# Reordered start of the up-projection's Strassen–Winograd pipeline on ScalarE and VectorE (`hidden_up`)

A Trainium2 kernel in raw Bass, reviewed for correctness before it was run.

## The reference

~~~python
import math
import jax, jax.numpy as jnp
from jax import lax
import numpy as np
D_MODEL = 1024
BATCH = 1
SEQ = 1024
DEPTH = 1
DEC_BATCH = 8
DEC_SEQ = 4
PAST_LEN = 4096
PAGE_SIZE = 128
MIX_ATTN = D_MODEL // 2
N_HEADS = 8
HEAD_DIM = MIX_ATTN // N_HEADS
N_KV_HEADS = 2
GROUP = N_HEADS // N_KV_HEADS
CONV_CH = D_MODEL - MIX_ATTN
CONV_W = 31
CMP_BLOCK = 32
CMP_STRIDE = 16
CMP_HID = 2 * HEAD_DIM
SLC_BLOCK = 64
TOP_K = 16
WINDOW = 512
Q_BLOCK = 128
D_FF = 4 * D_MODEL
PLE_DIM = 256
Q_COLS = N_HEADS * HEAD_DIM
KV_COLS = 2 * N_KV_HEADS * HEAD_DIM
GATE_COLS = 3 * N_HEADS
CONV_COLS = 2 * CONV_CH
N_IN = Q_COLS + 3 * KV_COLS + GATE_COLS + CONV_COLS
EPS = 1e-6
NEG = -1e30
FORCE_BONUS = 1e4
kernel_name = "nsa_conformer_parallel_heads_step"
F32 = jnp.float32
def rmsnorm(x, g):
    xf = x.astype(F32)
    y = xf * lax.rsqrt(jnp.mean(xf * xf, -1, keepdims=True) + EPS)
    return (y * g.astype(F32)).astype(x.dtype)
def layernorm(x, g, b):
    xf = x.astype(F32)
    mu = jnp.mean(xf, -1, keepdims=True)
    xc = xf - mu
    y = xc * lax.rsqrt(jnp.mean(xc * xc, -1, keepdims=True) + EPS)
    return (y * g.astype(F32) + b.astype(F32)).astype(x.dtype)
def alibi_slopes():
    s = 2.0 ** (-8.0 * np.arange(1, N_HEADS + 1) / N_HEADS)
    return jnp.asarray(s, F32).reshape(N_KV_HEADS, GROUP)
def masked_softmax(s, mask):
    s = jnp.where(mask, s, NEG)
    e = jnp.where(mask, jnp.exp(s - jnp.max(s, -1, keepdims=True)), 0.0)
    return e / jnp.maximum(jnp.sum(e, -1, keepdims=True), 1e-30)
def compress(kv, w1, w2, pe):
    B, T = kv.shape[:2]
    n_chunk = T // CMP_STRIDE
    c = kv[:, :n_chunk * CMP_STRIDE].reshape(B, n_chunk, CMP_STRIDE, 2, N_KV_HEADS, HEAD_DIM).astype(F32)
    lo = jnp.einsum('bnjchd,cjde->bnche', c, w1[:, :CMP_STRIDE])
    hi = jnp.einsum('bnjchd,cjde->bnche', c, w1[:, CMP_STRIDE:])
    pe_term = jnp.einsum('cjd,cjde->ce', pe, w1)
    pre = lo[:, :-1] + hi[:, 1:] + pe_term[:, None, :]
    return jnp.einsum('bnche,ced->bnchd', jax.nn.gelu(pre), w2).astype(F32)
def nsa_core(q, qpos, gates, cmp_kv, fetch, n_sel, win_kv, win_pos):
    B, Tq = q.shape[:2]
    slopes = alibi_slopes()[:, :, None, None]
    qg = q.reshape(B, Tq, N_KV_HEADS, GROUP, HEAD_DIM).astype(F32) * (HEAD_DIM ** -0.5)
    n_cmp = cmp_kv.shape[1]
    cmp_end = jnp.arange(n_cmp) * CMP_STRIDE + (CMP_BLOCK - 1)
    d_c = qpos[:, None] - cmp_end[None, :]
    s = jnp.einsum('btkgd,bnkd->bkgtn', qg, cmp_kv[:, :, 0]) - slopes * d_c.astype(F32)
    p_cmp = masked_softmax(s, d_c >= 0)
    o_cmp = jnp.einsum('bkgtn,bnkd->btkgd', p_cmp, cmp_kv[:, :, 1])
    ci = jnp.arange(n_cmp)[:, None] * CMP_STRIDE
    sj = jnp.arange(n_sel)[None, :] * SLC_BLOCK
    cover = ((ci + CMP_BLOCK > sj) & (ci < sj + SLC_BLOCK)).astype(F32)
    imp = jnp.einsum('bkgtn,nj->bktj', p_cmp, cover)
    jj = jnp.arange(n_sel)[None, :]
    cur = (qpos // SLC_BLOCK)[:, None]
    forced = (jj == 0) | (jj == cur) | (jj == cur - 1)
    score = jnp.where(jj * SLC_BLOCK <= qpos[:, None], imp, -1.0) + jnp.where(forced, FORCE_BONUS, 0.0)
    _, idx = lax.top_k(score, min(TOP_K, n_sel))
    sel = fetch(idx)
    kpos = idx[..., None] * SLC_BLOCK + jnp.arange(SLC_BLOCK)
    d_s = (qpos[:, None, None] - kpos).reshape(B, N_KV_HEADS, 1, Tq, -1)
    ksel = sel[..., 0, :].reshape(B, N_KV_HEADS, Tq, -1, HEAD_DIM).astype(F32)
    vsel = sel[..., 1, :].reshape(B, N_KV_HEADS, Tq, -1, HEAD_DIM).astype(F32)
    s = jnp.einsum('btkgd,bktmd->bkgtm', qg, ksel) - slopes * d_s.astype(F32)
    p = masked_softmax(s, d_s >= 0)
    o_slc = jnp.einsum('bkgtm,bktmd->btkgd', p, vsel)
    d_w = qpos[:, None] - win_pos[None, :]
    mask_w = (d_w >= 0) & (d_w < WINDOW) & (win_pos[None, :] >= 0)
    s = jnp.einsum('btkgd,bskd->bkgts', qg, win_kv[:, :, 0].astype(F32)) - slopes * d_w.astype(F32)
    p = masked_softmax(s, mask_w)
    o_win = jnp.einsum('bkgts,bskd->btkgd', p, win_kv[:, :, 1].astype(F32))
    g = gates.reshape(B, Tq, 3, N_KV_HEADS, GROUP, 1)
    o = g[:, :, 0] * o_cmp + g[:, :, 1] * o_slc + g[:, :, 2] * o_win
    return o.reshape(B, Tq, MIX_ATTN).astype(q.dtype)
def mixer_inputs(x, g, w_in):
    B, T = x.shape[:2]
    proj = rmsnorm(x, g) @ w_in
    cuts = [int(c) for c in np.cumsum([Q_COLS, KV_COLS, KV_COLS, KV_COLS, GATE_COLS])]
    q, kc, ks, kw, gt, cv = jnp.split(proj, cuts, axis=-1)
    kv = lambda a: a.reshape(B, T, 2, N_KV_HEADS, HEAD_DIM)
    gates = jax.nn.sigmoid(gt.astype(F32)).reshape(B, T, 3, N_HEADS)
    a, b = jnp.split(cv, 2, axis=-1)
    u = a * jax.nn.sigmoid(b)
    return q.reshape(B, T, N_HEADS, HEAD_DIM), kv(kc), kv(ks), kv(kw), gates, u
def conv_tail(hist, conv_w, conv_b, ln_g, ln_b):
    y = lax.conv_general_dilated(hist, conv_w[:, None, :].astype(hist.dtype), (1,), 'VALID',
                                 dimension_numbers=('NWC', 'WIO', 'NWC'),
                                 feature_group_count=CONV_CH) + conv_b
    y = layernorm(y, ln_g, ln_b)
    return y * jax.nn.sigmoid(y)
def layer_tail(x, mix, w_out, g_mlp, w_up, w_down, g_ple, w_ple, w_ple_gate, p):
    x = x + mix @ w_out
    x = x + jnp.square(jax.nn.relu(rmsnorm(x, g_mlp) @ w_up)) @ w_down
    x = x + (p @ w_ple) * jax.nn.sigmoid(rmsnorm(x, g_ple) @ w_ple_gate)
    return x
def nsa_prompt(q, kv_cmp, kv_slc, kv_win, gates, w1, w2, pe):
    B, T = q.shape[:2]
    cmp = compress(kv_cmp, w1, w2, pe)
    n_sel = T // SLC_BLOCK
    blocks = kv_slc.reshape(B, n_sel, SLC_BLOCK, 2, N_KV_HEADS, HEAD_DIM)
    bi = jnp.arange(B)[:, None, None, None]
    hi = jnp.arange(N_KV_HEADS)[None, :, None, None]
    fetch = lambda idx: blocks[bi, idx, :, :, hi, :]
    win_pad = jnp.pad(kv_win, ((0, 0), (WINDOW, 0), (0, 0), (0, 0), (0, 0)))
    def q_block(qs):
        qpos = qs + jnp.arange(Q_BLOCK)
        return nsa_core(lax.dynamic_slice_in_dim(q, qs, Q_BLOCK, 1), qpos,
                        lax.dynamic_slice_in_dim(gates, qs, Q_BLOCK, 1), cmp, fetch, n_sel,
                        lax.dynamic_slice_in_dim(win_pad, qs, WINDOW + Q_BLOCK, 1),
                        qs - WINDOW + jnp.arange(WINDOW + Q_BLOCK))
    out = lax.map(q_block, jnp.arange(T // Q_BLOCK, dtype=jnp.int32) * Q_BLOCK)
    return out.transpose(1, 0, 2, 3).reshape(B, T, MIX_ATTN)
def nsa_sample(q, kv_cmp, kv_slc, kv_win, gates, cache_cmp, cache_slc, cache_win, page_table, w1, w2, pe):
    DB, Tq = q.shape[:2]
    n_pages = page_table.shape[1]
    past_len = n_pages * PAGE_SIZE
    past_cmp = cache_cmp[page_table].reshape(DB, past_len, 2, N_KV_HEADS, HEAD_DIM)
    cmp = compress(jnp.concatenate([past_cmp, kv_cmp.astype(past_cmp.dtype)], 1), w1, w2, pe)
    nb_past = past_len // SLC_BLOCK
    nb_new = -(-Tq // SLC_BLOCK)
    n_sel = nb_past + nb_new
    bpp = PAGE_SIZE // SLC_BLOCK
    pool = cache_slc.reshape(-1, bpp, SLC_BLOCK, 2, N_KV_HEADS, HEAD_DIM)
    new_blocks = jnp.pad(kv_slc, ((0, 0), (0, nb_new * SLC_BLOCK - Tq), (0, 0), (0, 0), (0, 0)))
    new_blocks = new_blocks.reshape(DB, nb_new, SLC_BLOCK, 2, N_KV_HEADS, HEAD_DIM)
    bi = jnp.arange(DB)[:, None, None, None]
    hi = jnp.arange(N_KV_HEADS)[None, :, None, None]
    def fetch(idx):
        pj = jnp.minimum(idx, nb_past - 1)
        page = page_table[bi, pj // bpp]
        past = pool[page, pj % bpp, :, :, hi, :]
        new = new_blocks[bi, jnp.clip(idx - nb_past, 0, nb_new - 1), :, :, hi, :]
        return jnp.where((idx < nb_past)[..., None, None, None], past, new.astype(past.dtype))
    win_buf = cache_win.shape[1]
    win_all = jnp.concatenate([cache_win, kv_win.astype(cache_win.dtype)], 1)
    win_pos = past_len - win_buf + jnp.arange(win_buf + Tq)
    qpos = past_len + jnp.arange(Tq)
    out = nsa_core(q, qpos, gates, cmp, fetch, n_sel, win_all, win_pos)
    return out, win_all[:, -win_buf:]
def setup_inputs(seed: int = 0) -> dict:
    key = jax.random.key(seed)
    ks = jax.random.split(key, 32)
    nrm = lambda k, shape, scale: jax.random.normal(k, shape, F32) * scale
    n_pages = PAST_LEN // PAGE_SIZE
    used = DEC_BATCH * n_pages
    n_pool = used + max(1, used // 4)
    win_buf = min(WINDOW, PAST_LEN)
    page_table = jax.random.permutation(ks[0], n_pool)[:used].reshape(DEC_BATCH, n_pages).astype(jnp.int32)
    return {
        "x_prompt": nrm(ks[1], (BATCH, SEQ, D_MODEL), 1.0),
        "x_sample": nrm(ks[2], (DEC_BATCH, DEC_SEQ, D_MODEL), 1.0),
        "p_prompt": nrm(ks[3], (DEPTH, BATCH, SEQ, PLE_DIM), 1.0),
        "p_sample": nrm(ks[4], (DEPTH, DEC_BATCH, DEC_SEQ, PLE_DIM), 1.0),
        "cache_cmp_kv": nrm(ks[5], (DEPTH, n_pool, PAGE_SIZE, 2, N_KV_HEADS, HEAD_DIM), 1.0),
        "cache_slc_kv": nrm(ks[6], (DEPTH, n_pool, PAGE_SIZE, 2, N_KV_HEADS, HEAD_DIM), 1.0),
        "cache_win_kv": nrm(ks[7], (DEPTH, DEC_BATCH, win_buf, 2, N_KV_HEADS, HEAD_DIM), 1.0),
        "state_conv": nrm(ks[8], (DEPTH, DEC_BATCH, CONV_W - 1, CONV_CH), 0.5),
        "page_table": page_table,
        "g_attn": 1.0 + nrm(ks[9], (DEPTH, D_MODEL), 0.05),
        "w_in": nrm(ks[10], (DEPTH, D_MODEL, N_IN), D_MODEL ** -0.5),
        "w_cmp1": nrm(ks[11], (DEPTH, 2, CMP_BLOCK, HEAD_DIM, CMP_HID), (CMP_BLOCK * HEAD_DIM) ** -0.5),
        "w_cmp2": nrm(ks[12], (DEPTH, 2, CMP_HID, HEAD_DIM), CMP_HID ** -0.5),
        "pe_cmp": nrm(ks[13], (DEPTH, 2, CMP_BLOCK, HEAD_DIM), 0.1),
        "conv_w": nrm(ks[14], (DEPTH, CONV_W, CONV_CH), CONV_W ** -0.5),
        "conv_b": nrm(ks[15], (DEPTH, CONV_CH), 0.01),
        "ln_conv_g": 1.0 + nrm(ks[16], (DEPTH, CONV_CH), 0.05),
        "ln_conv_b": nrm(ks[17], (DEPTH, CONV_CH), 0.01),
        "w_out": nrm(ks[18], (DEPTH, D_MODEL, D_MODEL), D_MODEL ** -0.5),
        "g_mlp": 1.0 + nrm(ks[19], (DEPTH, D_MODEL), 0.05),
        "w_up": nrm(ks[20], (DEPTH, D_MODEL, D_FF), D_MODEL ** -0.5),
        "w_down": nrm(ks[21], (DEPTH, D_FF, D_MODEL), D_FF ** -0.5),
        "g_ple": 1.0 + nrm(ks[22], (DEPTH, D_MODEL), 0.05),
        "w_ple": nrm(ks[23], (DEPTH, PLE_DIM, D_MODEL), PLE_DIM ** -0.5),
        "w_ple_gate": nrm(ks[24], (DEPTH, D_MODEL, D_MODEL), D_MODEL ** -0.5),
        "g_final": 1.0 + nrm(ks[25], (D_MODEL,), 0.05),
    }
def reference(x_prompt, x_sample, p_prompt, p_sample, cache_cmp_kv, cache_slc_kv, cache_win_kv,
              state_conv, page_table, g_attn, w_in, w_cmp1, w_cmp2, pe_cmp, conv_w, conv_b,
              ln_conv_g, ln_conv_b, w_out, g_mlp, w_up, w_down, g_ple, w_ple, w_ple_gate, g_final):
    win_buf = cache_win_kv.shape[2]
    xp, xs = x_prompt, x_sample
    pc, psl, pw, pcv, sc, ssl, sw, scv = [], [], [], [], [], [], [], []
    for i in range(DEPTH):
        q, kc, ksl, kw, gt, u = mixer_inputs(xp, g_attn[i], w_in[i])
        attn = nsa_prompt(q, kc, ksl, kw, gt, w_cmp1[i], w_cmp2[i], pe_cmp[i])
        hist = jnp.pad(u, ((0, 0), (CONV_W - 1, 0), (0, 0)))
        conv = conv_tail(hist, conv_w[i], conv_b[i], ln_conv_g[i], ln_conv_b[i])
        xp = layer_tail(xp, jnp.concatenate([attn, conv], -1), w_out[i], g_mlp[i], w_up[i], w_down[i],
                        g_ple[i], w_ple[i], w_ple_gate[i], p_prompt[i])
        pc.append(kc)
        psl.append(ksl)
        pw.append(jnp.pad(kw, ((0, 0), (win_buf, 0), (0, 0), (0, 0), (0, 0)))[:, -win_buf:])
        pcv.append(hist[:, -(CONV_W - 1):])
        q, kc, ksl, kw, gt, u = mixer_inputs(xs, g_attn[i], w_in[i])
        attn, new_win = nsa_sample(q, kc, ksl, kw, gt, cache_cmp_kv[i], cache_slc_kv[i], cache_win_kv[i],
                                   page_table, w_cmp1[i], w_cmp2[i], pe_cmp[i])
        hist = jnp.concatenate([state_conv[i].astype(u.dtype), u], 1)
        conv = conv_tail(hist, conv_w[i], conv_b[i], ln_conv_g[i], ln_conv_b[i])
        xs = layer_tail(xs, jnp.concatenate([attn, conv], -1), w_out[i], g_mlp[i], w_up[i], w_down[i],
                        g_ple[i], w_ple[i], w_ple_gate[i], p_sample[i])
        sc.append(kc)
        ssl.append(ksl)
        sw.append(new_win)
        scv.append(hist[:, -(CONV_W - 1):])
    y_prompt = rmsnorm(xp, g_final)
    y_sample = rmsnorm(xs, g_final)
    return (y_prompt, y_sample, jnp.stack(pc), jnp.stack(psl), jnp.stack(pw), jnp.stack(pcv),
            jnp.stack(sc), jnp.stack(ssl), jnp.stack(sw), jnp.stack(scv))
_drawn_inputs = setup_inputs
def setup_inputs(seed=0):
    import zlib
    import numpy as np
    out = dict(_drawn_inputs(seed))
    spreads = {}
    factors = {'pe_cmp': 3.042, 'conv_b': 7.129, 'ln_conv_b': 8.0, 'g_ple': 22.639}
    for name, (base, spread) in spreads.items():
        noise = np.random.default_rng([zlib.crc32(name.encode()), seed]).standard_normal(out[name].shape)
        drawn = base * np.exp(spread * noise) if base else spread * noise
        out[name] = __import__('jax').numpy.asarray(drawn.astype(out[name].dtype))
    for name, factor in factors.items():
        out[name] = (out[name] * factor).astype(out[name].dtype)
    return out
~~~

## The kernel before

This version passed the check below.

Parts that the change does not touch are left out, as marked.

~~~python
from contextlib import ExitStack
import concourse.bass as bass
from concourse import mybir
ALU = mybir.AluOpType
ACT = mybir.ActivationFunctionType
AX_X = mybir.AxisListType.X
F32 = mybir.dt.float32
F32R = mybir.dt.float32r
I32 = mybir.dt.int32
ds = bass.ds
P = 128
D = 1024
KT = D // P
T = 1024
QB = T // P
B, NEW = 8, 4
SR = B * NEW
R = T + SR
NCH = 3
CH = R // NCH
PAST, PAGE = 4096, 128
NPG = PAST // PAGE
N_POOL = 320
H, KVH, G, DH = 8, 2, 4, 64
PAIRS = H // KVH
KVC = 2 * KVH * DH
C, CW = 512, 31
CT = C // P
HIST = CW - 1
STRIDE, CBLK = 16, 32
NCS = PAST // STRIDE - 1
NCP = T // STRIDE - 1
SELB = 64
NSEL = PAST // SELB + 1
WIN = 512
FF = 4 * D
PLE = 256
EPS = 1e-6
NEG = -1e30
GRP, ROWS = 4, 32
QSCALE = DH ** -0.5
COL_KV = H * DH
COL_GATE = COL_KV + 3 * KVC
COL_CONV = COL_GATE + 3 * H
# ... lines 45 to 47 left out
class Chip:
# ... lines 49 to 54 left out
    def sem(self, name):
        s = self.nc.alloc_semaphore(name=name)
# ... lines 57 to 66 left out
XT_OFF = 0
RSTD_OFF = 33 * K1
KCS_OFF = RSTD_OFF + 4352
VCS_OFF = KCS_OFF + 8 * K1
SMALL_OFF = VCS_OFF + 8 * K1
AREA = 58 * K1
# ... lines 73 to 162 left out
PROJ_OFF = AREA
U_OFF = PROJ_OFF + 42240
US_OFF = U_OFF + 17376
A_OFF = AREA + 64000
W1_OFF = A_OFF + 2 * 33792
WRAW_OFF = W1_OFF + 16 * K1
REST_OFF = WRAW_OFF + 4096
LATE_OFF = AREA + 149504
VW, VS, VC, KC, KS, KW = range(4, 10)
TILES = [("b", 0), ("a", 0), ("kv", KC), ("b", 1), ("a", 1), ("kv", VC), ("b", 2), ("a", 2), ("kv", VS), ("b", 3), ("a", 3), ("kv", VW),
         ("kv", KS), ("kv", KW), ("q", 0), ("q", 1), ("q", 2), ("q", 3), ("gate", 0)]
KV_COLUMNS = {KC: 0, VC: 1, KS: 2, VS: 3, KW: 4, VW: 5}
NT = len(TILES)
NR = QB + 1
X_BATCHES = ((0, 1, 2), (3, 4, 5), (6, 7, 8))
X_KEPT_ORDER = (0, 6, 7, 8, 2, 3, 4, 5, 1)
AUX = ([f"xn{r}" for r in range(NR)] + [f"xT{r}" for r in X_KEPT_ORDER[1:]] + ["state", "conv"] + [f"rows{r}" for r in range(NR)])
IN_TILE = {1: ("xT6", "xT7"), 2: ("xT8", "xT2"), 3: ("xT3", "xT4"), 4: ("xT5", "xT1"), 6: ("state",), 12: ("conv",),
           14: ("rows0", "rows1", "rows2"), 15: ("rows3", "rows4", "rows5"), 16: ("rows6", "rows7", "rows8")}
CPAIRS = [(None, 0), (None, 1)] + [(b, cc) for b in range(B) for cc in range(2)]
NPAIR = len(CPAIRS)
NST = 4 * NPAIR
HALF_T = STRIDE // 2
PROMPT_W = 68
NST_PROMPT = 8
SP_QUADS = 6
NORM_PAIR = 3
ROOT_PAIR = NORM_PAIR + 2 * NCH
SCALE_PAIR = ROOT_PAIR + 1
SILU_PAIR = SCALE_PAIR + NCH
TABLE_PAIR = NPAIR - 4
# ... lines 194 to 205 left out
def front(c):
# ... lines 207 to 240 left out
    LATE_A = A_OFF + 33792
# ... lines 242 to 246 left out
    NC = 2 * P
    X_OFF = U_OFF + 32 * K1
# ... lines 249 to 275 left out
    W = Weights(c, "win", WRAW_OFF, split_off=KCS_OFF)
    w_in = a["w_in"].rearrange("o (k p) n -> (o p) k n", p=P)
    g_dram = nc.dram_tensor("gates_sampled", [3, 2, P], F32, kind="Internal").ap()
    q_dram = nc.dram_tensor("q_spill", [P, PAIRS * R], F32, kind="Internal").ap()
    pe_dram = nc.dram_tensor("positions_as_chunks", [CBLK, 2, KVH, DH], F32, kind="Internal").ap()
    c.x_spill = nc.dram_tensor("x_spill", [P, KT * R], F32, kind="Internal").ap()
# ... lines 282 to 321 left out
    with (nc.psum_tensor("ps_ab", [P, 2, 512], F32) as ps_ab,
          nc.psum_tensor("ps_p1", [P, NCH, 512], F32) as ps1, nc.psum_tensor("ps_p0", [P, NCH, 512], F32) as ps0, nc.Block() as block):
# ... lines 324 to 828 left out
        def _(pe):
            NG = 3 * KT
# ... lines 831 to 1056 left out
        def _(dve):
            V_ = nc.vector
# ... lines 1059 to 1420 left out
NQ = NPG // 4
NZ = 2 * (NQ + 1)
QK_ = 4 * P
CLAMP = -1e20
MIX_OFF = AREA + 16896
HIY_OFF = AREA + 59136
S_OFF = AREA + 76032
PT_OFF = S_OFF + 38400
RAW_OFF = AREA + 143616
STAT_OFF = RAW_OFF + 8192
ROWS_FREE = B1_OFF + 8192
S_PLACE = {7: 0, 6: 6912, 5: 13312, 4: 0, 3: 5376, 1: 10880, 0: 13312, 2: 14592}
EARLY = [(i, ch) for i in range(2) for ch in range(len(chunks_of(i)))]
EARLY_PIECES = sum(KVH * len(chunks_of(i)[ch]) for i, ch in EARLY)
EARLY_ORDER = [(i, br, e) for i, ch in EARLY for br, _, _ in chunks_of(i)[ch] for e in range(KVH)]
EARLY_EXPS = 12
RAW_PLACE = (AREA + 8192, RAW_OFF, HIY_OFF, HIY_OFF + 8192, AREA)
def attend(c, ps):
    nc, a = c.nc, c.a
    S = c.S + [c.at(f"S{i}", [P, KVH, width_of(i)], F32, S_OFF + 2 * S_PLACE[i]) for i in range(2, QB)]
# ... lines 1441 to 1444 left out
    LOW = 1e20
    raw = [c.at(f"s_raw{s}", [P, 8, 256], F32, RAW_PLACE[s]) for s in range(5)]
    KT_ = [c.at(f"s_KT{s}", [P, QK_], F32, PT_OFF + 8192 + 2048 * s) for s in range(4)]
# ... lines 1448 to 1479 left out
    UNITS = [(g, i) for g in range(G) for i in range(QB)]
    NU = len(UNITS)
    CHUNKS = [chunks_of(i) for g, i in UNITS]
# ... lines 1483 to 1486 left out
    BLOCKS = [blocks_of(i) for g, i in UNITS]
    groups = [(n, k) for n in range(NU) for k in range(0, len(BLOCKS[n]), 2)]
    NG = len(groups)
    first_group = [next(m for m, (u, k) in enumerate(groups) if u == n) for n in range(NU)] + [NG]
    steps = [[m for m in range(a, min(a + 2, first_group[n + 1]))] for n in range(NU) for a in range(first_group[n], first_group[n + 1], 2)]
    NS = len(steps)
# ... lines 1493 to 1498 left out
    FIRST_QUAD, LAST_QUAD = 4, NS - 11
    START = [FIRST_QUAD + (LAST_QUAD - FIRST_QUAD) * z // (NZ - 1) for z in range(NZ)]
    CHOOSE = [0, START[NQ + 1] - 8]
# ... lines 1502 to 1511 left out
    TURNS, SCORES = [], [("p", n, ch) for n in range(2) for ch in range(len(CHUNKS[n]))]
# ... lines 1513 to 1539 left out
    PIECES = []
# ... lines 1541 to 1553 left out
    W = c.W_out
    c.mix_hi, c.mix_lo = c.sem("mix_hi_ready"), c.sem("mix_lo_ready")
    HALF_DMAS = lambda h: 2 if place(h // 2) == 0 else 8
# ... lines 1557 to 1565 left out
    SCALE_ORDER = [(br, e) for br in (1, 2, 0) for e in range(KVH)]
# ... lines 1567 to 1850 left out
    def on_dve(dve):
        V_ = nc.vector
# ... lines 1853 to 2017 left out
HID_OFF = AREA
ACT_OFF = S_OFF
K_ORDER = tuple(range(PAIRS, KT)) + tuple(range(PAIRS))
SPARE = (3, 7, 3)
# ... lines 2022 to 2029 left out
def rest(c):
    nc = c.nc
    before_attention(c)
    with nc.psum_tensor("ps", [P, 8, 512], F32) as ps, nc.Block() as block:
# ... lines 2034 to 2054 left out
HALF = R // 2
HC = HALF // 2
KH = KT // 2
NP = FF // P // 2
A2_OFF = S_OFF + 33792
Z_OFF = AREA + 16896
# ... lines 2061 to 2119 left out
def out_projection(c, ps):
# ... lines 2121 to 2125 left out
    W = c.W_out
    N = HalfOperands(c, 1, W.free, sq)
# ... lines 2128 to 2171 left out
                if t == 0:
                    pe.wait_ge(c.mix_lo, n + 1)
                for m, (w, x) in enumerate(((W.hi, hi), (W.hi, lo), (W.lo, hi))):
                    for j in range(NCH):
                        mm = nc.tensor.matmul(banks[t % 2][:, j, 0:CH], w[t % 2][:, k, :], x(k)[:, CH * j:CH * j + CH],
                                              start=(n == 0 and m == 0), stop=(n == KT - 1 and m == 2))
                if t == KT - 1 and n == CT - 1:
                    mm.then_inc(c.y_used, 1)
            mm.then_inc(W.done, 1)
    def add_rows(dve, t):
        dve.wait_ge(W.done, t + 1)
        nc.vector.tensor_tensor(three(c.xT[:, t, :]), banks[t % 2][:, :, 0:CH], three(c.xT[:, t, :]), ALU.add).then_inc(W.free, 1)
    def on_dve(dve):
        dve.wait_ge(x_back, 32)
        for t in range(KT - 1):
            add_rows(dve, t)
            N.dve(dve, t)
    c.add_out_rows = add_rows
    return on_sp, on_pool, on_act, on_pe, on_dve
FIRST_PRODUCTS = [(0, "p1"), (0, "p7"), (0, "p2"), (0, "p4"), (1, "p1"), (0, "p5"), (0, "p6"), (0, "p3")]
FIRST_BANKS = (0, 1, 2, 3, 0, 1, 2, 0, 1, 3, 2)
KINDS = ("p1", "p2", "p6", "p7", "p4", "p5", "p3")
PRODUCTS = FIRST_PRODUCTS + [(n, kind) for n in range(1, NP) for kind in KINDS if (n, kind) != (1, "p1")]
AT = {p: s for s, p in enumerate(PRODUCTS)}
NS_UP = len(PRODUCTS)
def hidden_up(c, ps):
    nc, a = c.nc, c.a
    N, before = c.N_out, c.W_out
    up = a["w_up"].rearrange("o (k p) n -> p (o k) n", p=P)
    raw = [c.at(f"up_raw{s}", [P, KT, 2 * P], F32, (RAW_OFF, AREA + 50688)[s]) for s in range(2)]
    w_hi = [c.at(f"up_hi{s}", [P, KH, P], F32R, KCS_OFF + 2048 * s) for s in range(4)]
    w_lo = [c.at(f"up_lo{s}", [P, KH, P], F32R, KCS_OFF + 8192 + 2048 * s) for s in range(4)]
    w_sum = [c.at(f"up_sum{s}", [P, KH, P], F32, KCS_OFF + 8192 + 2048 * s) for s in range(4)]
    cs1, cs2 = c.at("cs1", [P, R], F32, Z_OFF), c.at("cs2", [P, R], F32, Z_OFF + 4224)
    t2_neg = c.at("t2_neg", [P, KH, P], F32, Z_OFF + 8448)
    tmp1 = [c.at(f"tmp1_{s}", [P, HALF], F32, (Z_OFF + 10496, c.dead_off)[s]) for s in range(2)]
    tmp2, tmp7 = [c.at(f"tmp{n}", [P, HALF], F32, Z_OFF + 12608 + 2112 * i) for i, n in enumerate((2, 7))]
    warm_root = c.at("warm_root", [P, 1], F32, AREA - 32)
    c.h_dram = nc.dram_tensor("hidden", [FF // P, P, R], F32, kind="Internal").ap()
    raw_loaded = [c.sem(f"up_raw_loaded{s}") for s in range(2)]
    hi_ready, lo_ready, done = c.sem("up_hi_ready"), c.sem("up_lo_ready"), c.sem("up_done")
    t3, t2_part, t2, t4, t1 = c.sem("t3_made"), c.sem("t2_part"), c.sem("t2_made"), c.sem("t4_made"), c.sem("t1_made")
    p1_kept, p7_kept = c.sem("p1_kept"), c.sem("p7_kept")
    u2, u3, u4 = c.sem("u2_made"), c.sem("u3_made"), c.sem("u4_made")
    c11, c21, c12, c22 = c.sem("c11_made"), c.sem("c21_made"), c.sem("c12_made"), c.sem("c22_made")
    r1, r2, h1, h2 = c.sem("r1_made"), c.sem("r2_made"), c.sem("h1_made"), c.sem("h2_made")
    h_stored = [c.sem("h1_stored"), c.sem("h2_stored")]
    summed, rooted, inverse = c.sem("n1_summed"), c.sem("n1_root"), c.sem("n1_inverse")
    consumed = {"p1": p1_kept, "p2": c11, "p6": u2, "p7": p7_kept, "p4": c21, "p5": u4, "p3": c12}
    def block(n, row, col):
        return raw[n % 2][:].rearrange("p (k e) f -> p k e f", e=2)[:, :, row, P * col:P * col + P]
    def bank_of(s):
        return 2 * (FIRST_BANKS[s] if s < len(FIRST_BANKS) else s % 4)
    def product_before(s):
        return next(x for x in range(s - 1, -1, -1) if bank_of(x) == bank_of(s))
    def region(n, kind):
        bank = bank_of(AT[n, kind])
        return ps[:, bank:bank + 2, 0:HC]
    def two(ap):
        return ap.rearrange("p (j n) -> p j n", n=HC)
    def raw_there(eng, n):
        eng.wait_ge(raw_loaded[n % 2], 16 * (n // 2 + 1))
    def on_sp(sp):
        def pair(n):
            if n == 0:
                sp.wait_ge(before.lo_ready, KT)
            elif n == 1:
                sp.wait_ge(before.done, KT)
            else:
                sp.wait_ge(lo_ready, AT[n - 2, "p3"] + 1)
            sp.dma_start(raw[n % 2][:], up[:, :, 2 * P * n:2 * P * n + 2 * P]).then_inc(raw_loaded[n % 2], 16)
        def store(n, half):
            if n == 0:
                sp.wait_ge((r1, r2)[half], 1)
            else:
                sp.wait_ge((h1, h2)[half], n)
            sp.dma_start(c.h_dram[2 * n + half], (cs1, cs2)[half][:]).then_inc(h_stored[half], 16)
        pair(0)
        pair(1)
        for b in range(B):
            c.store(sp, a["sample_win"][0, b, 0:WIN - NEW], a["cache_win_kv"][0, b, NEW:WIN])
        c.store(sp, a["sample_conv"][0, :, 0:HIST - NEW, :], a["state_conv"][0, :, NEW:HIST, :])
        for n in range(NP - 2):
            pair(n + 2)
            store(n, 0)
            store(n, 1)
        c.store_hidden = store
    def on_pool(pool):
        def low(s):
            n, kind = PRODUCTS[s]
            src = {"p1": lambda: block(n, 0, 0), "p2": lambda: block(n, 1, 0), "p3": lambda: block(n, 1, 1),
                   "p6": lambda: t2_neg[:]}.get(kind, lambda: w_sum[s % 4][:])()
            pool.wait_ge(hi_ready, s + 1)
            nc.gpsimd.tensor_tensor(w_lo[s % 4][:], src, w_hi[s % 4][:].bitcast(F32), ALU.subtract).then_inc(lo_ready, 1)
        def third(n):
            pool.wait_ge(p7_kept, n + 1)
            pool.wait_ge(u2, n + 1)
            after(pool, h_stored[0], 16 * n)
            nc.gpsimd.tensor_tensor(cs1[:, HALF:R], tmp2[:], tmp7[:], ALU.add).then_inc(u3, 1)
        def lower_right(n):
            pool.wait_ge(c12, n + 1)
            nc.gpsimd.tensor_tensor(cs2[:, HALF:R], cs2[:, HALF:R], tmp7[:], ALU.add).then_inc(c22, 1)
        for s in range(3):
            low(s)
        N.pool(pool, KT - 1)
        low(3)
        for s in range(4, NS_UP):
            n, kind = PRODUCTS[s - 4]
            if s == AT[0, "p6"] + 3:
                third(0)
            elif kind == "p7" and n:
                third(n)
            low(s)
            if kind == "p3":
                lower_right(n)
        third(NP - 1)
        c.lower_right = lower_right
    def on_act(act):
        def high(s):
            n, kind = PRODUCTS[s]
            if s >= 4:
                act.wait_ge(done, s - 3)
            elif s < 2:
                act.wait_ge(before.done, KT - 1)
            else:
                act.wait_ge(before.done, KT)
            if kind in ("p1", "p2", "p3"):
                raw_there(act, n)
                src = block(n, int(kind != "p1"), int(kind == "p3"))
            elif kind == "p6":
                act.wait_ge(t2, n + 1)
                src = t2_neg[:]
            else:
                act.wait_ge({"p7": t3, "p4": t4, "p5": t1}[kind], n + 1)
                src = w_sum[s % 4][:]
            nc.scalar.activation(w_hi[s % 4][:], src, ACT.Copy).then_inc(hi_ready, 1)
        def keep_p1(n):
            act.wait_ge(done, AT[n, "p1"] + 1)
            after(act, u2, n - 1)
            after(act, c11, n - 1)
            nc.scalar.activation(two(tmp1[n % 2][:]), region(n, "p1"), ACT.Copy).then_inc(p1_kept, 1)
        def keep_p7(n):
            act.wait_ge(done, AT[n, "p7"] + 1)
            after(act, c22, n)
            nc.scalar.activation(two(tmp7[:]), region(n, "p7"), ACT.Copy).then_inc(p7_kept, 1)
        def square(n, half):
            act.wait_ge((r1, r2)[half], n + 1)
            x = (cs1, cs2)[half]
            nc.scalar.activation(x[:], x[:], ACT.Square).then_inc((h1, h2)[half], 1)
        def s1_part(m):
            nc.scalar.activation(N.s1[2][:, m, :], N.x(2 * m, 1), ACT.Copy, scale=N.g(2 * m)).then_inc(N.s1_part, 1)
        def operand_high(ops, made, ready, m):
            act.wait_ge(made, m + 1)
            nc.scalar.activation(ops[0][:, m, :], ops[2][:, m, :], ACT.Copy).then_inc(ready, 1)
        s1_high = lambda m: operand_high(N.s1, N.s1_sum, N.s1_hi, m)
        s2_high = lambda m: operand_high(N.s2, N.s2_sum, N.s2_hi, m)
        s4_high = lambda m: operand_high(N.s4, N.s4_sum, N.s4_hi, m)
        nc.scalar.activation(warm_root[:], c.eps[:], ACT.Sqrt)
        high(0)
        high(1)
        act.wait_ge(c.y_used, 1)
        for m in range(3):
            s1_part(m)
        for m in range(3):
            s1_high(m)
        for m in range(3):
            s2_high(m)
        high(2)
        N.act(act, KT - 1)
        s1_part(3)
        high(3)
        keep_p1(0)
        s1_high(3)
        s2_high(3)
        keep_p7(0)
        high(4)
        high(5)
        high(6)
        act.wait_ge(N.added, KT)
        s4_high(0)
        act.wait_ge(summed, 1)
        act.wait_ge(c.zeroed, 2)
        nc.scalar.activation(three(c.rstd[:]), ps[:, 2:2 + NCH, 0:CH], ACT.Sqrt, bias=c.eps_col[:, 0:1], scale=1.0 / D).then_inc(rooted, 1)
        for m in range(1, KH):
            s4_high(m)
        high(7)
        keep_p1(1)
        high(8)
        high(9)
        high(10)
        for s in range(11, NS_UP):
            n, kind = PRODUCTS[s - 4]
            if kind == "p1":
                keep_p1(n)
            elif kind == "p7":
                keep_p7(n)
            high(s)
            if kind == "p5" and n:
                square(n, 0)
            elif kind == "p2" and n >= 2:
                square(n - 1, 1)
        c.keep_p7, c.square_hidden = keep_p7, square
    def on_pe(pe):
        def product(s, first=None):
            n, kind = PRODUCTS[s]
            bank = bank_of(s)
            ops, c0 = {"p1": (N.a11, 0), "p2": (N.a2, 0), "p4": (N.a2, HALF), "p7": (N.s3, 0), "p5": (N.s1, 0), "p6": (N.s2, 0), "p3": (N.s4, 0)}[kind]
            pe.wait_ge(hi_ready, s + 1)
            for k in range(KH):
                if first is not None:
                    first(k)
                for m in range(2):
                    for j in range(2):
                        nc.tensor.matmul(ps[:, bank + j, 0:HC], w_hi[s % 4][:, k, :], ops[m][:, k, c0 + HC * j:c0 + HC * j + HC],
                                         start=(k == 0 and m == 0), stop=False)
            pe.wait_ge(lo_ready, s + 1)
            for k in range(KH):
                for j in range(2):
                    mm = nc.tensor.matmul(ps[:, bank + j, 0:HC], w_lo[s % 4][:, k, :], ops[0][:, k, c0 + HC * j:c0 + HC * j + HC],
                                          start=False, stop=(k == KH - 1))
            mm.then_inc(done, 1)
        def mean_squares():
            pe.wait_ge(N.added, KT)
            pe.wait_ge(p7_kept, 1)
            pe.wait_ge(c11, 1)
            for j in range(NCH):
                mm = nc.tensor.matmul(ps[:, 2 + j, 0:CH], c.ones[:], c.rstd[:, CH * j:CH * j + CH], start=True, stop=True)
            mm.then_inc(summed, 1)
        pe.wait_ge(before.free, KT - 1)
        pe.wait_ge(N.lo, KT - 1)
        product(0)
        pe.wait_ge(N.s3_lo, KH)
        product(1)
        pe.wait_ge(before.free, KT)
        product(2, lambda k: pe.wait_ge(N.lo, 2 * k + 2))
        pe.wait_ge(c.o_kept, c.n_units)
        product(3)
        mean_squares()
        for s in range(4, NS_UP):
            n, kind = PRODUCTS[product_before(s)]
            if s == 5:
                pe.wait_ge(rooted, 1)
            pe.wait_ge(consumed[kind], n + 1)
            made = {(0, "p5"): N.s1_lo, (0, "p6"): N.s2_lo, (0, "p3"): N.s4_lo}.get(PRODUCTS[s])
            product(s, made and (lambda k: pe.wait_ge(made, k + 1)))
    def on_dve(dve):
        V_ = nc.vector
        def slot(n, kind):
            s = AT[n, kind]
            if s >= 4:
                dve.wait_ge(done, s - 3)
            elif s < 2:
                dve.wait_ge(before.done, KT - 1)
            else:
                dve.wait_ge(before.done, KT)
            return w_sum[s % 4][:]
        def make_t3(n):
            raw_there(dve, n)
            V_.tensor_tensor(slot(n, "p7"), block(n, 1, 1), block(n, 0, 1), ALU.subtract).then_inc(t3, 1)
        def make_t2(n):
            raw_there(dve, n)
            if n:
                dve.wait_ge(lo_ready, AT[n - 1, "p6"] + 1)
            V_.tensor_tensor(t2_neg[:], block(n, 0, 1), block(n, 1, 1), ALU.subtract).then_inc(t2_part, 1)
            dve.wait_ge(t2_part, n + 1)
            V_.tensor_tensor(t2_neg[:], t2_neg[:], block(n, 0, 0), ALU.subtract).then_inc(t2, 1)
        def make_t4(n):
            dve.wait_ge(t2, n + 1)
            V_.tensor_tensor(slot(n, "p4"), block(n, 1, 0), t2_neg[:], ALU.add).then_inc(t4, 1)
        def make_t1(n):
            V_.tensor_tensor(slot(n, "p5"), block(n, 0, 1), block(n, 0, 0), ALU.subtract).then_inc(t1, 1)
        def upper_left(n):
            dve.wait_ge(done, AT[n, "p2"] + 1)
            dve.wait_ge(p1_kept, n + 1)
            after(dve, h_stored[0], 16 * n)
            V_.tensor_tensor(two(cs1[:, 0:HALF]), region(n, "p2"), two(tmp1[n % 2][:]), ALU.add).then_inc(c11, 1)
        def second(n):
            dve.wait_ge(done, AT[n, "p6"] + 1)
            dve.wait_ge(p1_kept, n + 1)
            after(dve, u3, n)
            V_.tensor_tensor(two(tmp2[:]), region(n, "p6"), two(tmp1[n % 2][:]), ALU.add).then_inc(u2, 1)
        def fourth(n):
            dve.wait_ge(done, AT[n, "p5"] + 1)
            dve.wait_ge(u2, n + 1)
            after(dve, h_stored[1], 16 * n)
            V_.tensor_tensor(two(cs2[:, HALF:R]), region(n, "p5"), two(tmp2[:]), ALU.add).then_inc(u4, 1)
        def lower_left(n):
            dve.wait_ge(done, AT[n, "p4"] + 1)
            dve.wait_ge(u3, n + 1)
            V_.tensor_tensor(two(cs1[:, HALF:R]), region(n, "p4"), two(cs1[:, HALF:R]), ALU.add).then_inc(c21, 1)
        def upper_right(n):
            dve.wait_ge(done, AT[n, "p3"] + 1)
            dve.wait_ge(u4, n + 1)
            V_.tensor_tensor(two(cs2[:, 0:HALF]), region(n, "p3"), two(cs2[:, HALF:R]), ALU.add).then_inc(c12, 1)
        def rectify(n, half):
            if half == 0:
                dve.wait_ge(c11, n + 1)
                dve.wait_ge(c21, n + 1)
            else:
                dve.wait_ge(c12, n + 1)
                dve.wait_ge(c22, n + 1)
            x = (cs1, cs2)[half][:]
            V_.scalar_tensor_tensor(out=x, in0=x, scalar=0.0, in1=c.rstd[:] if n else x, op0=ALU.max, op1=ALU.mult).then_inc((r1, r2)[half], 1)
        def s1_sum(m):
            dve.wait_ge(N.s1_part, m + 1)
            x = N.s1[2][:, m, :]
            V_.scalar_tensor_tensor(out=x, in0=N.x(2 * m + 1, 1), scalar=N.g(2 * m + 1), in1=x, op0=ALU.mult, op1=ALU.add).then_inc(N.s1_sum, 1)
        def s2_sum(m):
            dve.wait_ge(N.s1_sum, m + 1)
            V_.scalar_tensor_tensor(out=N.s2[2][:, m, :], in0=N.x(2 * m, 0), scalar=N.g(2 * m), in1=N.s1[2][:, m, :],
                                    op0=ALU.mult, op1=ALU.subtract).then_inc(N.s2_sum, 1)
        def s4_sum(m):
            dve.wait_ge(N.s2_sum, m + 1)
            V_.scalar_tensor_tensor(out=N.s4[2][:, m, :], in0=N.x(2 * m + 1, 0), scalar=N.g(2 * m + 1), in1=N.s2[2][:, m, :],
                                    op0=ALU.mult, op1=ALU.add).then_inc(N.s4_sum, 1)
        def operand_low(ops, high, ready, m):
            dve.wait_ge(high, m + 1)
            V_.tensor_tensor(ops[1][:, m, :], ops[2][:, m, :], ops[0][:, m, :].bitcast(F32), ALU.subtract).then_inc(ready, 1)
        def invert(j):
            dve.wait_ge(rooted, 1)
            x = c.rstd[:, CH * j:CH * j + CH]
            V_.reciprocal(x, x).then_inc(inverse, 1)
        make_t3(0)
        for m in range(3):
            s1_sum(m)
        for m in range(3):
            s2_sum(m)
        for m in range(3):
            operand_low(N.s1, N.s1_hi, N.s1_lo, m)
        c.add_out_rows(dve, KT - 1)
        make_t2(0)
        N.dve(dve, KT - 1)
        make_t4(0)
        s1_sum(3)
        s2_sum(3)
        operand_low(N.s1, N.s1_hi, N.s1_lo, 3)
        upper_left(0)
        make_t1(0)
        for m in range(KH):
            s4_sum(m)
        for m in range(KH):
            operand_low(N.s2, N.s2_hi, N.s2_lo, m)
        for m in range(KH):
            operand_low(N.s4, N.s4_hi, N.s4_lo, m)
        make_t2(1)
        second(0)
        fourth(0)
        lower_left(0)
        rectify(0, 0)
        make_t3(1)
        make_t4(1)
        upper_right(0)
        make_t1(1)
        invert(0)
        second(1)
        upper_left(1)
        invert(1)
        rectify(0, 1)
        invert(2)
        lower_left(1)
        make_t2(2)
        fourth(1)
        dve.wait_ge(inverse, NCH)
        rectify(1, 0)
        for n in range(2, NP):
            upper_right(n - 1)
            make_t3(n)
            make_t4(n)
            upper_left(n)
            make_t1(n)
            rectify(n - 1, 1)
            second(n)
            if n + 1 < NP:
                lower_left(n)
                rectify(n, 0)
                make_t2(n + 1)
                fourth(n)
        c.last_pair = lower_left, rectify, fourth, upper_right
    c.up_done, c.up_lo, c.h_stored, c.consumed = done, lo_ready, h_stored, consumed
    return on_sp, on_pool, on_act, on_pe, on_dve
BLOCK_KINDS = ("p1", "p2", "p7", "p6", "p4", "p3", "p5")
BLOCK_GROUPS = 3
F_BLOCKS = 2
NSTEP = len(BLOCK_KINDS) * BLOCK_GROUPS
NM = KT // 2
T_KINDS = ("p7", "p6", "p4", "p5")
SUM_KINDS = ("p7", "p6", "p3", "p5")
TWO_LOADS = ("p7", "p5")
STEP_KIND = [BLOCK_KINDS[st % 7] for st in range(NSTEP)]
def down_blocks(c, ps):
    nc, a = c.nc, c.a
    down = a["w_down"].rearrange("o (k p) n -> p (o k) n", p=P)
    slots = [S_OFF + 16896 * n for n in range(3)]
    op_hi = [c.at(f"dn_op_hi{n}", [P, KH, HALF], F32R, slots[n]) for n in range(3)]
    op_lo = [c.at(f"dn_op_lo{n}", [P, KH, HALF], F32R, slots[n] + 8448) for n in range(3)]
    op_first = [c.at(f"dn_op_first{n}", [P, KH, HALF], F32, slots[n]) for n in range(3)]
    op_raw = [c.at(f"dn_op_raw{n}", [P, KH, HALF], F32, slots[n] + 8448) for n in range(3)]
    t_sum = c.at("dn_t_sum", [P, KH, NM * P], F32, S_OFF + 50688)
    u = c.at("dn_u", [P, NM, HALF], F32, AREA + 33792)
    run = c.at("dn_run", [P, KH, HALF], F32, AREA + 42240)
    BLOCK_OFF = ({(0, 0): RAW_OFF, (1, 0): AREA + 59136, (0, 1): AREA + 67328, (1, 1): AREA + 50688},
                 {(0, 0): AREA, (1, 1): AREA + 8192, (0, 1): AREA + 16384, (1, 0): AREA + 24576})
    blocks = [{jk: c.at(f"dn_w{n}_{jk[0]}{jk[1]}", [P, KH, NM * P], F32, off) for jk, off in BLOCK_OFF[n].items()} for n in range(2)]
    w_hi = [c.at(f"dn_hi{n}", [P, KH, P], F32R, KCS_OFF + 2048 * n) for n in range(4)]
    w_lo = [c.at(f"dn_lo{n}", [P, KH, P], F32R, KCS_OFF + 8192 + 2048 * n) for n in range(4)]
    block_loaded = [{jk: c.sem(f"dn_w{n}_{jk[0]}{jk[1]}_loaded") for jk in BLOCK_OFF[n]} for n in range(2)]
    op_loaded = [c.sem(f"dn_op_loaded{n}") for n in range(3)]
    t_made, op_sum, op_high_ready, op_low_ready = c.sem("dn_t_made"), c.sem("dn_op_sum"), c.sem("dn_op_hi"), c.sem("dn_op_lo")
    hi_ready, lo_ready, done, kept, joined = c.sem("dn_hi"), c.sem("dn_lo"), c.sem("dn_done"), c.sem("dn_kept"), c.sem("dn_joined")
    def n_kept(st, mp):
        if st < 0:
            return 0
        per = [2 if k in ("p1", "p7", "p5") else 1 for k in STEP_KIND]
        return 2 * sum(per[:st]) + per[st] * (mp + 1)
    def n_sums(st, h):
        return 2 * sum(k in SUM_KINDS for k in STEP_KIND[:st]) + h + 1
    def n_turns(st, mp):
        return 2 * sum(k in T_KINDS for k in STEP_KIND[:st]) + mp + 1
    def t_user_before(st):
        return next((x for x in range(st - 1, -1, -1) if STEP_KIND[x] in T_KINDS), None)
    def operand_there(eng, st):
        eng.wait_ge(op_loaded[st % 3], 16 * sum(2 if STEP_KIND[x] in TWO_LOADS else 1 for x in range(st % 3, st + 1, 3)))
    def block_there(eng, st, jk):
        g = st // 7
        eng.wait_ge(block_loaded[g % 2][jk], 16 * KH * (g // 2 + 1))
        return blocks[g % 2][jk]
    def on_sp(sp):
        def block(g, j, e):
            f0 = F_BLOCKS + 8 * g
            src = down[:, f0:f0 + 8, :].rearrange("p (q j) (m e c) -> p j e q m c", j=2, e=2, c=P)[:, j, e]
            dst = blocks[g % 2][j, e][:].rearrange("p q (m c) -> p q m c", c=P)
            for q in range(KH):
                sp.dma_start(dst[:, q], src[:, q]).then_inc(block_loaded[g % 2][j, e], 16)
        def operand(st):
            f0, n, kind = F_BLOCKS + 8 * (st // 7), st % 3, STEP_KIND[st]
            if st >= 3:
                sp.wait_ge(done, 4 * (st - 2))
            else:
                sp.wait_ge(c.up_done, AT[NP - 1, ("p1", "p7", "p4")[st]] + 1)
            for half in range(2):
                sp.wait_ge(c.h_stored[half], 16 * (f0 // 2 + 4))
            def load(dst, i, j):
                src = c.h_dram[f0:f0 + 8].rearrange("(q j) p r -> j p q r", j=2)[j]
                sp.dma_start(dst[n][:], src[:, :, HALF * i:HALF * i + HALF]).then_inc(op_loaded[n], 16)
            if kind == "p7":
                load(op_first, 0, 0)
                load(op_raw, 1, 0)
            elif kind == "p5":
                load(op_first, 1, 0)
                load(op_raw, 1, 1)
            else:
                load(op_raw, *{"p1": (0, 0), "p2": (0, 1), "p3": (0, 1), "p4": (1, 1), "p6": (1, 1)}[kind])
        sp.wait_ge(c.up_lo, AT[NP - 2, "p3"] + 1)
        block(0, 0, 0)
        c.store_hidden(NP - 2, 0)
        operand(0)
        c.store_hidden(NP - 2, 1)
        sp.wait_ge(c.up_done, AT[NP - 1, "p6"] + 1)
        block(0, 1, 0)
        operand(1)
        c.store_hidden(NP - 1, 0)
        operand(2)
        block(0, 0, 1)
        sp.wait_ge(c.up_lo, NS_UP)
        block(0, 1, 1)
        c.store_hidden(NP - 1, 1)
        operand(3)
        sp.wait_ge(c.up_done, NS_UP)
        for half in range(2):
            sp.wait_ge(c.h_stored[half], 16 * NP)
        for j, e in ((0, 0), (1, 1), (0, 1), (1, 0)):
            block(1, j, e)
        for st in range(4, NSTEP):
            operand(st)
            if st == 9:
                sp.wait_ge(lo_ready, 28)
                for j, e in ((0, 0), (1, 1), (0, 1), (1, 0)):
                    block(2, j, e)
    def on_pool(pool):
        def low(q):
            st, m = divmod(q, NM)
            src = {"p1": (0, 0), "p2": (1, 0), "p3": (1, 1)}.get(STEP_KIND[st])
            src = blocks[st // 7 % 2][src] if src else t_sum
            pool.wait_ge(hi_ready, q + 1)
            nc.gpsimd.tensor_tensor(w_lo[q % 4][:], src[:, :, P * m:P * m + P], w_hi[q % 4][:].bitcast(F32), ALU.subtract).then_inc(lo_ready, 1)
        low(0)
        low(1)
        low(2)
        c.lower_right(NP - 1)
        for q in range(3, NM * NSTEP):
            low(q)
    def on_act(act):
        def weights_high(q):
            st, m = divmod(q, NM)
            kind = STEP_KIND[st]
            if q < 4:
                act.wait_ge(c.up_done, NS_UP - 3 + q)
            else:
                act.wait_ge(done, q - 3)
            if kind in T_KINDS:
                act.wait_ge(t_made, n_turns(st, m // 2))
                src = t_sum
            else:
                src = block_there(act, st, {"p1": (0, 0), "p2": (1, 0), "p3": (1, 1)}[kind])
            nc.scalar.activation(w_hi[q % 4][:], src[:, :, P * m:P * m + P], ACT.Copy).then_inc(hi_ready, 1)
        def operand_high(st, h):
            n, kind, x = st % 3, STEP_KIND[st], slice(2 * h, 2 * h + 2)
            if kind in SUM_KINDS:
                act.wait_ge(op_sum, n_sums(st, h))
            else:
                operand_there(act, st)
            src = run if kind in ("p7", "p6", "p3") else op_raw[n]
            nc.scalar.activation(op_hi[n][:, x, :], src[:, x, :], ACT.Copy).then_inc(op_high_ready, 1)
# ... lines 2685 to 2727 left out
    def on_dve(dve):
        V_ = nc.vector
# ... lines 2730 to 2827 left out
GROUPS = (4, 4)
F_FIRST = (0, 4)
F_ORDER = tuple(range(F_BLOCKS + 8 * BLOCK_GROUPS, FF // P)) + (0, 1)
F_PLACE = [AREA + 8448 * i for i in (0, 1, 5, 6, 2, 3, 4, 7)]
UNSCALED = (F_ORDER.index(0), F_ORDER.index(1))
N_DOWN = len(GROUPS) * KT
def hidden_down(c, ps):
    nc, a = c.nc, c.a
    NF = len(F_ORDER)
# ... lines 2837 to 2841 left out
    W = Weights(c, "wd", RAW_OFF, 2, KT, KCS_OFF)
    N = NextNorm(c, "m", 2, W.free, sq, N_DOWN - KT)
    c.W_mlp, c.N_mlp, c.sq = W, N, sq
    PK = PLE // P
# ... lines 2846 to 2968 left out
    def on_dve(dve):
        V_ = nc.vector
# ... lines 2971 to 3016 left out
PARTS = ((0, 768, ((0, 384), (384, 768))), (768, R, ((768, R),)))
USES = [(0, r, r) for r in range(KT)] + [(1, r, 6 + n) for n, r in enumerate((6, 7, 5, 4, 3, 2, 1, 0))]
NUSE = len(USES)
def embedding(c, ps):
    nc, a = c.nc, c.a
    PK = PLE // P
# ... lines 3023 to 3038 left out
    FIRST_ROW = KT + 2
    LAST_USES = (KT - 1, NUSE - 1)
# ... lines 3041 to 3043 left out
    TURN_BANKS, SUM_BANK = (1, 5, 3), 2
    LATE_BANKS = {6: 0, 7: 4, 8: 6}
# ... lines 3046 to 3247 left out
    def on_dve(dve):
        V_ = nc.vector
# ... lines 3250 to 3297 left out
INPUTS = ("x_prompt", "x_sample", "p_prompt", "p_sample", "cache_cmp_kv", "cache_slc_kv", "cache_win_kv", "state_conv",
          "page_table", "g_attn", "w_in", "w_cmp1", "w_cmp2", "pe_cmp", "conv_w", "conv_b", "ln_conv_g", "ln_conv_b",
          "w_out", "g_mlp", "w_up", "w_down", "g_ple", "w_ple", "w_ple_gate", "g_final")
OUTPUTS = (("y_prompt", (1, T, D)), ("y_sample", (B, NEW, D)),
# ... lines 3302 to 3305 left out
def kernel(**inputs):
# ... lines 3307 to 3312 left out
    for name in INPUTS:
        x = _np.ascontiguousarray(inputs[name])
        arrays[f"in_{name}_dram"] = x
        tensors[name] = nc.dram_tensor(f"in_{name}_dram", x.shape, _mybir.dt.from_np(x.dtype), kind="ExternalInput").ap()
    for name, shape in OUTPUTS:
        tensors[name] = nc.dram_tensor(f"out_{name}_dram", shape, _mybir.dt.float32, kind="ExternalOutput").ap()
# ... lines 3319 to 3322 left out
~~~

## The change

At the hand-over from the output projection to the up-projection, the work that the first products wait for should come before work that is needed only several products later. VectorE now adds the last output row tile, makes the `t2` and `t4` weight sums and finishes the norm's last step before it forms `s2` and the low part of `s1`. ScalarE rounds the weights of the third and fourth products before it rounds `s2`. VectorE also drains the first pair's `p6` and `p5` results before it builds the second pair's `t2`.

~~~diff
--- before.py
+++ after.py
@@ -2333,14 +2333,14 @@
         for m in range(3):
             s1_part(m)
         for m in range(3):
             s1_high(m)
-        for m in range(3):
-            s2_high(m)
         high(2)
         N.act(act, KT - 1)
         s1_part(3)
         high(3)
+        for m in range(3):
+            s2_high(m)
         keep_p1(0)
         s1_high(3)
         s2_high(3)
         keep_p7(0)
@@ -2493,16 +2493,16 @@
             V_.reciprocal(x, x).then_inc(inverse, 1)
         make_t3(0)
         for m in range(3):
             s1_sum(m)
+        c.add_out_rows(dve, KT - 1)
+        make_t2(0)
+        N.dve(dve, KT - 1)
+        make_t4(0)
         for m in range(3):
             s2_sum(m)
         for m in range(3):
             operand_low(N.s1, N.s1_hi, N.s1_lo, m)
-        c.add_out_rows(dve, KT - 1)
-        make_t2(0)
-        N.dve(dve, KT - 1)
-        make_t4(0)
         s1_sum(3)
         s2_sum(3)
         operand_low(N.s1, N.s1_hi, N.s1_lo, 3)
         upper_left(0)
@@ -2512,11 +2512,11 @@
         for m in range(KH):
             operand_low(N.s2, N.s2_hi, N.s2_lo, m)
         for m in range(KH):
             operand_low(N.s4, N.s4_hi, N.s4_lo, m)
-        make_t2(1)
         second(0)
         fourth(0)
+        make_t2(1)
         lower_left(0)
         rectify(0, 0)
         make_t3(1)
         make_t4(1)
~~~

## The check

The check is the build for the chip, then a run in the instruction-level simulator with its race detector on. The run must end, and the outputs must be finite and agree with the reference within bounds. The ways it can end:

A. it passes
B. a data race: two accesses to the same memory (SBUF, PSUM or DRAM) that nothing orders, a PSUM bank conflict among them
C. a semaphore race: a wait that different increments can meet, or an increment or clear that is not ordered with a wait and can change what the wait sees
D. deadlock or hang: instructions wait on each other for ever, whether the build finds the cycle, the simulator stops, or the run times out
E. NaN or inf turns up in an output or on the way
F. wrong values: finite, but they differ from the reference by more than the check allows
G. a read of memory that was never written or still holds another tile's data, or an access out of bounds
H. the build refuses the kernel: no space, an operand or instruction that the hardware rules do not allow, or a check of the builder such as low-precision accumulation
I. the chip stops the program with an error

## The review, before the run

The arithmetic, addresses and semaphore targets are unchanged. Only program order on ScalarE and VectorE moves, so the risks are a new wait cycle, an ordering that relied on the old sequence, and a buffer reused too early.

**Wait cycle at the start (least trusted place).**
- ScalarE now reaches `high(3)` before `s2_high(0..2)`. `high(3)` waits `t4 >= 1` from `make_t4(0)`.
- VectorE before `make_t4(0)` runs `make_t3(0)`, `s1_sum(0..2)`, `add_out_rows`, `make_t2(0)` and `N.dve(KT-1)`.
- `s1_sum(0..2)` needs `s1_part(0..2)`, which ScalarE issues earlier. `add_out_rows` needs `W.done` at 8, from PE.
- `N.dve(KT-1)` is not shown. Its natural partner `N.act(KT-1)` is still before `high(3)`, and their order relative to `add_out_rows` is unchanged.
- Nothing before `make_t4(0)` needs an `s2_high`.
- VectorE then runs `s2_sum(0..2)`, which releases `s2_high(0..2)`. `operand_low(N.s1…)` for 0..2 needs `s1_high(0..2)`, already issued.
- `s1_sum(3)` needs `s1_part(3)`, issued before `high(3)`.
- `operand_low` for `s1` at m=3 needs `s1_high(3)`, which follows `keep_p1(0)`. That waits `done >= 1`, and product 0 uses only `N.a11`. `s2_sum(3)` precedes it, so `s2_high(3)` is also released.

**Wait cycle around `make_t2(1)`.**
- `second(0)` waits `done >= 7` (p6 is s=6), and `fourth(0)` waits `done >= 6`.
- Product 6 needs `hi_ready` and `lo_ready` at 7, `s2_lo`, `c11` and, through s=5, `rooted`.
- None of these needs `t2 >= 2`. The first consumer of that is `high(9)`, after `high(6)`, the root, `high(7)`, `keep_p1(1)` and `high(8)`.
- On Pool, `third(0)` comes at s=9, after `low(8)`. It needs only `u2` and `p7_kept`. No cycle.

**`t2_neg` reuse.** `make_t2(1)` overwrites it under `lo_ready >= AT[0,"p6"]+1 = 7`. `low(6)` waits `hi_ready >= 7`, so both the ScalarE and Pool readers are finished. `make_t4(0)` is earlier on VectorE, and `high(3)` waits for its `t4` ahead of the `hi_ready` count that `low(6)` waits for. `t2_part` still counts 1, then 2.

**`s1` and `s2` buffers.**
- `s2_sum(m)` still precedes `operand_low(N.s1, m)`, as it did in the kernel before.
- `s2_sum` waits `s1_sum >= m+1`. `s4_sum` waits `s2_sum`. Each `operand_low` waits the matching high count.
- All increments remain in m order, reaching 4 each.
- The `s2` writes only move later, so an older reader of that memory (the `y_used` protection) has more time.
- The writers newly placed ahead of them are `xT[:,7,:]`, `t2_neg`, `w_sum[3]`, `w_hi[2..3]`, the norm step at 7 and `s1_part(3)`, which writes row 3 of the `s1` sum. The sums for m=0..2 read x tiles 0..5, and `s4_sum` still reads `xT` later. A norm-step write into `s2` would have damaged the earlier version too.

**Weight slots.** `make_t4(0)` and `high(2)`/`high(3)` still wait `before.done` at KT. `make_t2(0)` still follows `add_out_rows`, whose `W.done` wait covers the output projection's last reads. `make_t1(0)` waits `done >= 2`.

**PSUM.** p6 is in banks 4–5, reused at s=10 under `u2`. p5 is in 2–3, reused at s=8 under `u4`. p4 is in 6–7, reused at s=9 under `c21`. `mean_squares` uses 2–4 after `p7_kept` and `c11`, and s=5 waits `rooted`. Draining p6 and p5 earlier adds no access to a bank being written.

**Result buffers.** `second(1)` waits `u3 >= 1` before it rewrites `tmp2`, and its `done` wait also covers `fourth(0)`, because PE waits `u4 >= 1` before product 8. `lower_left(0)` still waits `u3`. `keep_p7(1)` waits `c22 >= 1`.

**Numerics, shapes, dtypes.** No operand or operation changes, and every PE read of `s1`, `s2` and `s4` is gated by its `_lo` count.

The remaining doubt is the unseen body of the norm step.

A 94%, B 2%, C 0.5%, D 2%, E 0.3%, F 0.6%, G 0.3%, H 0.2%, I 0.1%

Forecast: A.

## The result

The version passed the check. It also gave the right result on a Trainium2 chip.

## An earlier try

An earlier version of this change failed with a data race:

~~~text
RaceCondition: Single-core race (core 0)
READ(mix_lo_9994) without proper synchronization with prior op WRITE(t2_neg_10085) which is DVE instruction #1320, but this READ is only synchronized with DVE instructions through #1312.
Prior Instruction I-28848 : DVE TensorTensor wait:S[t2_part]>=1 out=[dt.float32@t2_neg_10085_set:[[512, 128], [1, 512]]] in=[dt.float32@t2_neg_10085_set:[[512, 128], [1, 512]], dt.float32@up_raw0_10069_set:[[2048, 128], [512, 4], [1, 128]]] op=AluOpType.subtract  update:S[t2_made]++1
Current Instruction I-20863 :  PE Matmult out=[dt.float32@ps_set+2048:[[4096, 128], [1, 352]]] in=[dt.float32r@mix_lo_9994_set+2112:[[4224, 128], [1, 352]], dt.float32r@wo_hi1_10000_set+256:[[1024, 128], [1, 128]]] start_tensor_calc=False stop_tensor_calc=False tile_size=(128, 128) tile_position=(0, 0) 
~~~

From that version to this one:

~~~diff
--- before.py
+++ after.py
@@ -2486,24 +2486,24 @@
                                     op0=ALU.mult, op1=ALU.add).then_inc(N.s4_sum, 1)
         def operand_low(ops, high, ready, m):
             dve.wait_ge(high, m + 1)
             V_.tensor_tensor(ops[1][:, m, :], ops[2][:, m, :], ops[0][:, m, :].bitcast(F32), ALU.subtract).then_inc(ready, 1)
         def invert(j):
             dve.wait_ge(rooted, 1)
             x = c.rstd[:, CH * j:CH * j + CH]
             V_.reciprocal(x, x).then_inc(inverse, 1)
         make_t3(0)
-        make_t2(0)
         for m in range(3):
             s1_sum(m)
         c.add_out_rows(dve, KT - 1)
+        make_t2(0)
+        N.dve(dve, KT - 1)
         make_t4(0)
-        N.dve(dve, KT - 1)
         for m in range(3):
             s2_sum(m)
         for m in range(3):
             operand_low(N.s1, N.s1_hi, N.s1_lo, m)
         s1_sum(3)
         s2_sum(3)
         operand_low(N.s1, N.s1_hi, N.s1_lo, 3)
         upper_left(0)
         make_t1(0)
~~~

## Which parts matter

Each of these was run through the same check:

- the change without its part at lines 2337 to 2338 (from `for m in range(3):`) of the kernel before: deadlocked ("DeadlockException: Deadlock detected! / simulate(): machine quiescent with 10 timeline(s) still parked — deadlock: /   core 0 I-13915: parked on SemWait { wait: SyncWait { sync_type: semaphore, id: 159, ant_name: Some("up_lo_ready"), wait_mode: sem_ge_imm, wait_value: Some(8), wait_reg: None }, receive_overhead_ns: 0 }")
- the change without its part at lines 2343 to 2343 (from `keep_p1(0)`) of the kernel before: read memory that it had not written, or went out of bounds ("RuntimeError: Attempt to read data for sbuf tensor s2_hi_10063 (id: 194) accessed memory that's potentially conflicting with /   - y_hi_9991 (line 54, ")
- the change without its part at lines 2497 to 2497 (from `for m in range(3):`) of the kernel before: deadlocked ("DeadlockException: Deadlock detected! / simulate(): machine quiescent with 11 timeline(s) still parked — deadlock: /   core 0 I-13915: parked on SemWait { wait: SyncWait { sync_type: semaphore, id: 159, ant_name: Some("up_lo_ready"), wait_mode: sem_ge_imm, wait_value: Some(8), wait_reg: None }, receive_overhead_ns: 0 }")

## Why

The change moves work on ScalarE and VectorE. Operands, addresses and semaphore targets stay as they were, so what has to hold is what the old sequence ordered silently.

**`t2_neg` over the output projection's operand.**
- `t2_neg` lies at `Z_OFF + 8448`, and `Z_OFF` and `MIX_OFF` are both `AREA + 16896`.
- The earlier try called `make_t2(0)` straight after `make_t3(0)`. No output-projection wait printed before it goes past the one in `slot(0, "p7")`: s is 1, so `before.done` at 7, which covers row tiles 0 to 6.
- Tile 7's reads were then not ordered before the write. The race names an output-projection matmul with `mix_lo_9994_set+2112` and weights `wo_hi1`, the odd slot.
- 2112 fp32 elements are 8448 bytes. If `mix_lo` begins at `MIX_OFF` (its allocation is left out), the two start at the same byte.
- Now `add_out_rows(dve, KT - 1)` comes first. Its `dve.wait_ge(W.done, t + 1)` waits for 8, after all those reads.
- The fix also put `make_t4(0)` after `N.dve(dve, KT - 1)`. Whether that swap was needed was not run.

**The wait cycle that the two moves avoid together.**
- On VectorE, `s2_sum(0)` now stands behind `N.dve(dve, KT - 1)` and `make_t4(0)`. On ScalarE, the first `s2_high(0)` stands behind `high(2)`, `N.act(act, KT - 1)` and `high(3)`.
- The run that kept the old `s2_high` loop before `high(2)`, beside the new one, deadlocked. There ScalarE stops at `s2_high(0)`, waiting for `s2_sum`. `N.act(act, KT - 1)` is queued behind it.
- VectorE must pass `N.dve(dve, KT - 1)` before it reaches `s2_sum(0)`. The cycle closes if that norm step waits for ScalarE's half. Both bodies are left out, so this link is inferred.
- The printed parked wait, `up_lo_ready` at 8, fits SP's `pair(2)`: `AT[0, "p3"] + 1` is 8. That is a waiter further down, not the cause.
- In the final order, `high(3)` needs `t4`, and nothing visible on VectorE before `make_t4(0)` needs an `s2_high`.

**`s2` rows and their counts.**
- The run without the inserted `s2_high` loop left only `s2_high(3)`. `operand_low(N.s2, …)` for m=0 waits only for a count of 1, which row 3's increment would meet.
- The printed error has `s2_hi` read where `y_hi` data still lay. A count does not say which row was written; program order does.
- In the final version rows 0, 1, 2 and 3 are written in that order. `act.wait_ge(c.y_used, 1)` still stands before them all.

**The four VectorE calls.** Leaving out the inserted group removes them altogether. `t4` then never reaches 1, `add_out_rows` never frees tile 7, and the run deadlocked. This shows that they are needed, not where they must stand.

**`make_t2(1)` after `fourth(0)`.**
- `second(0)` and `fourth(0)` need `done` at 7 and 6. The first user of `t2 >= 2` on another engine is `high(9)`, the weights of `(1, "p6")`.
- The rewrite of `t2_neg` still waits for `lo_ready` at 7, after `low(6)` has read it.
- This move was not run on its own. Nor was any gain in time shown.

## On a chip

This version also gave the right result on a Trainium2 chip, so the values stand beyond the simulator for that run. Neither pass shows that the new order is faster, and no timing is printed. One chip run also does not replace the ordering argument, since the Trainium skill's page "VectorE: DVE Perf Modes" records that dependent VectorE instructions with no semaphore between them can read stale data; here that argument rests on the code's waits, such as `dve.wait_ge(t2_part, n + 1)`.

## The review in hindsight

The forecast was right. Two steps decided it. The first was "`make_t2(0)` still follows `add_out_rows`, whose `W.done` wait covers the output projection's last reads", which is the very ordering that the earlier try lacked. The second was the walk through VectorE up to `make_t4(0)`, ending in "Nothing before `make_t4(0)` needs an `s2_high`", together with the remark that `N.act(KT-1)` is still before `high(3)`.

One gap is real. The first point stands as a single clause under weight slots, and the review does not say that `t2_neg` lies in the area where the mixed operand is placed. `Z_OFF` and `MIX_OFF` are both printed as `AREA + 16896`, so the shared address could have been suspected, although the allocation of `mix_lo` is left out, and this was the overlap that the earlier try got wrong. The review also does not say that ScalarE's move is required by VectorE's, as the run with the old loop kept shows. The doubt that it left open, the body of the norm step, was a fair one.

## What to carry to other kernels

When a write is moved earlier on an engine, work out from the offsets which older tensor holds those bytes, and find the wait that covers its last reader; here a wait for 7 row tiles in place of 8 was a race. When work is moved back on one engine, check every engine that waits for it, because an unmoved waiter can stand in front of what the moved work needs. Where a semaphore only counts, dropping one producer can let another row's increment meet the wait, so check that rows are produced in the order in which they are counted.
